# A change to a kernel

A Trainium2 kernel in Tile. Each change is traced through the code before it is run; then its result is given, and at the end why.

## The inputs

From the reference program:

~~~python
D_MODEL = 1024
BATCH = 1
SEQ = 2048
DEPTH = 1
HEAD_DIM = 64
A_Q_HEADS = 8
A_KV_HEADS = 2
A_WINDOW = 128
B_GROUPS = ((128, 1), (512, 4), (2048, 16))
B_HEADS_PER_GROUP = 8
A_WIDTH = A_Q_HEADS * HEAD_DIM
B_WIDTH = B_HEADS_PER_GROUP * HEAD_DIM
N_BRANCHES = 2
N_BUCKETS = 32
MAX_DISTANCE = 1024
REL_HEADS = A_Q_HEADS + len(B_GROUPS) * B_HEADS_PER_GROUP
PROJ_SIZES = (A_WIDTH, A_KV_HEADS * HEAD_DIM, A_KV_HEADS * HEAD_DIM,
              len(B_GROUPS) * B_WIDTH, len(B_GROUPS) * B_WIDTH, len(B_GROUPS) * B_WIDTH,
              A_WIDTH, B_WIDTH, N_BRANCHES * D_MODEL)
IN_WIDTH = sum(PROJ_SIZES)
EPS = 1e-6
NEG_INF = -1e30
kernel_name = "hybrid_gated_window_dilated_attention_block"
_drawn_inputs = setup_inputs
def setup_inputs(seed: int = 0) -> dict:
    key = jax.random.key(seed)
    ks = jax.random.split(key, 16)
    f32 = jnp.float32
    x = jax.random.normal(ks[0], (BATCH, SEQ, D_MODEL), f32)
    norm_gain = 1.0 + 0.02 * jax.random.normal(ks[1], (DEPTH, D_MODEL), f32)
    w_in = jax.random.normal(ks[2], (DEPTH, D_MODEL, IN_WIDTH), f32) * D_MODEL ** -0.5
    q_norm_a = 1.0 + 0.02 * jax.random.normal(ks[3], (DEPTH, HEAD_DIM), f32)
    k_norm_a = 1.0 + 0.02 * jax.random.normal(ks[4], (DEPTH, HEAD_DIM), f32)
    q_norm_b = 1.0 + 0.02 * jax.random.normal(ks[5], (DEPTH, HEAD_DIM), f32)
    k_norm_b = 1.0 + 0.02 * jax.random.normal(ks[6], (DEPTH, HEAD_DIM), f32)
    sink_a = 0.5 * jax.random.normal(ks[7], (DEPTH, A_Q_HEADS), f32)
    rel_bias = 0.5 * jax.random.normal(ks[8], (N_BUCKETS, REL_HEADS), f32)
    w_branch_a = jax.random.normal(ks[9], (DEPTH, A_WIDTH, D_MODEL), f32) * A_WIDTH ** -0.5
    w_branch_b = jax.random.normal(ks[10], (DEPTH, B_WIDTH, D_MODEL), f32) * B_WIDTH ** -0.5
    b_merge = 0.1 * jax.random.normal(ks[11], (DEPTH, N_BRANCHES, D_MODEL), f32)
    w_out = jax.random.normal(ks[12], (DEPTH, D_MODEL, D_MODEL), f32) * D_MODEL ** -0.5
    return {"x": x, "norm_gain": norm_gain, "w_in": w_in, "q_norm_a": q_norm_a,
            "k_norm_a": k_norm_a, "q_norm_b": q_norm_b, "k_norm_b": k_norm_b,
            "sink_a": sink_a, "rel_bias": rel_bias, "w_branch_a": w_branch_a,
            "w_branch_b": w_branch_b, "b_merge": b_merge, "w_out": w_out}
def setup_inputs(seed=0):
    import zlib
    import numpy as np
    out = dict(_drawn_inputs(seed))
    spreads = {}
    factors = {'norm_gain': 8.0,
     'q_norm_a': 8.0,
     'k_norm_a': 8.0,
     'q_norm_b': 8.0,
     'k_norm_b': 8.0,
     'sink_a': 8.0,
     'rel_bias': 3.027,
     'b_merge': 8.0}
    for name, (base, spread) in spreads.items():
        noise = np.random.default_rng([zlib.crc32(name.encode()), seed]).standard_normal(out[name].shape)
        drawn = base * np.exp(spread * noise) if base else spread * noise
        out[name] = jnp.asarray(drawn.astype(out[name].dtype))
    for name, factor in factors.items():
        out[name] = (out[name] * factor).astype(out[name].dtype)
    return out
~~~

## The kernel

This version passes the check below. Parts that the changes do not touch are left out, as marked.

~~~python
from contextlib import ExitStack
import heapq
import itertools
import numpy as np
import concourse.bass as bass
import concourse.tile as tile
from concourse import mybir
from concourse.masks import make_identity
F32 = mybir.dt.float32
F16 = mybir.dt.float16
I32 = mybir.dt.int32
AF = mybir.ActivationFunctionType
OP = mybir.AluOpType
AX = mybir.AxisListType
PSUM = bass.MemoryType.PSUM
DRAM = bass.MemoryType.DRAM
S = 2048
D = 1024
NT = S // 128
NCH = D // 128
HD = 64
EPS = 1e-6
DIL = (1, 4, 16)
# ... lines 24 to 29 stand in the diff
        us.append(("B", p, 1))
        if p == 0:
            us.append(("A", 1, 0))
        us.append(("B", p, 2))
        us.append(("B", p, 0))
    return us
UNITS = unit_order()
NU = len(UNITS)
NPAIR = 8 * NU
# ... lines 39 to 41 left out
LAGS = {'A': (-0.03, 0, 0.017, 0.174, 0.274, 0.354, 0.434), 'B': (-0.1, 0, 0.06, 0.2, 0.32, 0.42, 0.52)}
LV = {'A': 1.065, 'B': 1.743}
OUT = 0.007
A_MERGE = (0.08, 0.2, 0.501, 0.531, 1.225, 0.625)
# ... lines 46 to 66 stand in the diff
    G = nc.gpsimd
    T = nc.tensor
    es = ExitStack()
    cst = es.enter_context(tc.tile_pool(name="cst", bufs=1))
    xs = ExitStack()
    xp = xs.enter_context(tc.tile_pool(name="xp", bufs=1, side="right"))
    wp = es.enter_context(tc.tile_pool(name="wp", bufs=2))
    sm = es.enter_context(tc.tile_pool(name="sm", bufs=4))
    us = es.enter_context(tc.tile_pool(name="us", bufs=1))
    ubuf = us.tile([128, 192], F32, name="ubuf")
    ucount = [0]
    def ucol():
        ucount[0] += 1
        return ubuf[:, ucount[0] - 1:ucount[0]]
    dr = es.enter_context(tc.tile_pool(name="dr", bufs=1, space=DRAM))
    serial = itertools.count()
    idf = cst.tile([128, 128], F32, name="idf")
# ... lines 84 to 91 stand in the diff
        p = sm.tile([128, 1], F32, name="pw_p")
        V.tensor_scalar(p[:].bitcast(I32), m[:].bitcast(I32), 0x7F800000, None, OP.bitwise_and)
        r = sm.tile([128, 1], F32, name="pw_r")
        V.reciprocal(r[:], p[:])
        s = ucol()
        inv = ucol()
# ... lines 98 to 115 stand in the diff
    def w_load(u, parts=(0, 1, 2, 3)):
        if u not in wtiles:
            wtiles[u] = [raw_tile()]
        raw = wtiles[u][0]
# ... lines 120 to 136 stand in the diff
        V.tensor_scalar(p[:].bitcast(I32), p[:].bitcast(I32), 0x7F800000, None, OP.bitwise_and)
        s = ucol()
        inv = ucol()
        V.tensor_scalar(s[:], p[:], 2.0 ** 14, None, OP.mult)
        V.reciprocal(inv[:], s[:])
        return s, inv
    def w_square(u, i):
        raw = wtiles[u][0]
# ... lines 145 to 153 stand in the diff
        wtiles[u] = [raw, s, inv, wh, wl]
    def w_hi(u, i):
        n = 384 if u < NU else 256
        raw, s, inv, wh, wl = wtiles[u]
        c = slice(2 * i, 2 * i + 2)
        A.activation(wh[:, c, :n], raw[:, c, :n], AF.Copy, scale=s[:])
    def w_lo(u, i):
        n = 384 if u < NU else 256
        raw, s, inv, wh, wl = wtiles[u]
        c = slice(2 * i, 2 * i + 2)
# ... lines 164 to 169 stand in the diff
    def w_split(u):
        for i in range(4):
            w_hi(u, i)
            w_lo(u, i)
# ... lines 174 to 177 left out
    def rs_newton(a, yv, r, n, pool):
        t = sm.tile([128, 10], F32, name="rs_t")
        tv = t[:, :n]
        for i in range(3):
            if pool:
                G.tensor_tensor(tv, yv, yv, OP.mult)
                G.tensor_tensor(tv, tv, a, OP.mult)
                G.tensor_scalar(tv, tv, -0.5, 1.5, OP.mult, OP.add)
                G.tensor_tensor(r if i == 2 else yv, tv, yv, OP.mult)
                continue
            V.tensor_tensor(tv, yv, yv, OP.mult)
            V.scalar_tensor_tensor(tv, tv, -0.5, a, OP.mult, OP.mult)
            V.scalar_tensor_tensor(r if i == 2 else yv, tv, 1.5, yv, OP.add, OP.mult)
# ... lines 191 to 197 stand in the diff
    gp = main.enter_context(tc.tile_pool(name="gp", bufs=1))
    pj_p = main.enter_context(tc.tile_pool(name="pj", bufs=2, space=PSUM))
    s_p = main.enter_context(tc.tile_pool(name="sp", bufs=3, space=PSUM))
    pt_p = main.enter_context(tc.tile_pool(name="pt", bufs=1, space=PSUM))
# ... lines 202 to 205 left out
    def tproj(ps, wh, wl, c0, q, nch=NCH, XHt=XH, XLt=XL, ch0=0):
        for f in tproj_list(ps, wh, wl, c0, q, nch, XHt, XLt, ch0):
            f()
    def tproj_list(ps, wh, wl, c0, q, nch=NCH, XHt=XH, XLt=XL, ch0=0):
        n = 3 * nch
        ts = slice(512 * q, 512 * q + 512)
        out = []
        for ch in range(ch0, ch0 + nch):
            for w, xx in ((wh, XHt), (wh, XLt), (wl, XHt)):
                i = len(out)
                out.append(lambda w=w, xx=xx, ch=ch, i=i: T.matmul(
# ... lines 217 to 299 stand in the diff
        jk = sp0.tile([128, D], F16, name="jk")
# ... lines 301 to 314 stand in the diff
            cc = 4 * h + c
            T.transpose(ps[:, c, :], xts[t][:, 128 * cc:128 * cc + 128], idf[:])
    def x_hi(t, h):
        A.activation(XH[:, 4 * h:4 * h + 4, 128 * t:128 * t + 128], xps[t, h][:], AF.Copy)
# ... lines 319 to 324 stand in the diff
        m = sm.tile([128, 1], F32, name="gm")
        V.tensor_reduce(m[:], g[:], AX.X, OP.max, apply_absolute_value=True)
        s, i = pow2(m[:], f"g{b}")
# ... lines 328 to 331 left out
        V.tensor_scalar(nsig[:], s[:], -(2.0 ** 8), None, OP.mult)
        GT.append(g)
        ISIG.append(isig)
# ... lines 335 to 346 stand in the diff
        at(b + X_STEP[2], x_scale, t)
        for h in range(2):
            at(b + X_STEP[3] + X_STEP[6] * h, x_turn, t, h)
            at(b + X_STEP[4] + X_STEP[6] * h, x_hi, t, h)
            at(b + X_STEP[4] + X_STEP[6] * h + X_STEP[7], x_lo, t, h)
# ... lines 352 to 378 stand in the diff
            m()
        return pos + share
    pos = 0
    for q in range(4):
# ... lines 383 to 385 left out
        for c in range(2):
            mm, after = g_step(c, q)
# ... lines 388 to 392 left out
    wk = main.enter_context(tc.tile_pool(name="wk", bufs=2, reuse_waits="tile"))
    bp = main.enter_context(tc.tile_pool(name="bp", bufs=1, reuse_waits="tile"))
    def xclass(X, g, r):
        return X[:].rearrange("p c (j d) -> p c d j", d=DIL[g])[:, :, r, :]
    class Unit:
        def __init__(self, u):
# ... lines 399 to 409 left out
            self.shift = self.kind == "B" and self.n > 1
            self.v, self.kq, self.t, self.done = {}, {}, {}, {}
            if self.kind == "A" or self.g == 0:
                self.nm = us.tile([128, NT, self.nq], F32, name=f"nm{self.kind}", bufs=2)
# ... lines 414 to 426 stand in the diff
            b = bp.tile([128, 4, N_BIAS_A] if big else [128, 4, 128], F32, name=f"b{self.u % 2}")
            if self.kind == "A":
                self.bias = b
                nc.sync.dma_start(out=b[:], in_=bias_a[self.idx])
            else:
                self.bias = b[:].rearrange("p a b -> p (a b)")[:, :2 * N_BIAS_B].rearrange("p (a b) -> p a b", a=2)
# ... lines 433 to 449 stand in the diff
            self.nh = un.nq + un.nk
            self.ps, self.vt = {}, {}
        def matmuls(self, i):
            un, (r, c) = self.un, self.subsets[i]
            self.ps[i] = ps = pj_p.tile([128, 512], F32, name="pj")
# ... lines 455 to 662 left out
    class YPart:
        def __init__(self, chunk, q, y):
            self.chunk, self.q, self.y = chunk, q, y
        def load(self):
# ... lines 667 to 682 stand in the diff
            k = 4 * self.chunk + self.q
            V.tensor_reduce(ymx[:, k:k + 1], self.o[:], AX.X, OP.max, apply_absolute_value=True)
        def store(self):
            nc.sync.dma_start(out=ytd[self.chunk][:, 512 * self.q:512 * self.q + 512], in_=self.o[:])
# ... lines 687 to 698 stand in the diff
        sh = [128, 4, 4]
        n2, e1, e2 = (sm.tile(sh, F32, name=f"am_{k}", bufs=2) for k in "nef")
        sd = sm.tile(sh, F32, name="am_sd", bufs=2)
# ... lines 702 to 722 left out
    def b_merge_q(t, un, zz, q):
        j = un.idx
        wscs = [ws[("B", j, g)] for g in range(3)]
        nm = zz[:, :, :, :, 65]
# ... lines 727 to 749 left out
        def sums():
# ... lines 751 to 753 left out
            V.tensor_tensor(y, zz[:, 0, :, :, 0:HD], zz[:, 1, :, :, 0:HD], OP.add)
            V.tensor_tensor(y, y, zz[:, 2, :, :, 0:HD], OP.add)
            if q % 2:
# ... lines 757 to 837 stand in the diff
        u, j = divmod(t, 8)
        steps = [(f, args) for f, *args in fill.pop(t, [])]
        if u < NU:
            if j == 0:
                un = Unit(u)
                at(t + .02, un.bias_load)
                at(t + .6, un.scales)
# ... lines 845 to 859 stand in the diff
            items = [Item(un, r, b, h0) for r, b in new for h0 in ((0, 2) if un.kind == "A" else (0,))]
            for it in items:
                step = .25 if un.kind == "A" else .5
# ... lines 863 to 870 left out
        for share, f, i, args in streams:
            until(pos)
            if args is None:
                mm, after = f(i), ()
            else:
                mm, after = f(*args)
            for k, m in enumerate(mm):
                until(pos + share * k / len(mm))
                m()
            pos += share
            for k, a in enumerate(after):
# ... lines 882 to 908 stand in the diff
    rho, invb = {}, []
    bnd = ucol()
    for k, (s, inv) in enumerate(((sa, ia), (sb, ib))):
        mi = ucol()
# ... lines 913 to 918 left out
        for c in range(4 * k, 4 * k + 4):
            rho[c] = ucol()
            V.tensor_tensor(rho[c][:], rm[:], yi[c][:], OP.mult)
        iv = ucol()
# ... lines 923 to 932 stand in the diff
        raw, wh, wl = wtiles[u][0], wtiles[u][3], wtiles[u][4]
        for c in range(8):
            A.activation(wh[:, c, 256:384], raw[:, c, 256:384], AF.Copy, scale=rho[c][:])
            V.scalar_tensor_tensor(wl[:, c, 256:384], raw[:, c, 256:384], rho[c][:], wh[:, c, 256:384],
                                   OP.mult, OP.subtract)
# ... lines 938 to 951 left out
            nc.sync.dma_start(out=m[:, :, k, :], in_=mtd[:, :, k, t0:t0 + n].rearrange("c p t -> p c t"))
    br_split(NU + 1)
# ... lines 954 to 984 stand in the diff
                    w_scale(u + 1)
                elif q == 2:
# ... lines 987 to 998 stand in the diff
                m0 = raw_tile()[:].rearrange("p a b -> p (a b)").bitcast(F16).rearrange(
                    "p (c k t) -> p c k t", c=8, k=2)
# ... lines 1001 to 1003 left out
    with tc.tile_pool(name="f3", bufs=1, side="right", reuse_waits="tile") as f3:
# ... lines 1005 to 1029 left out
    half, exact = 16, 8
# ... lines 1031 to 1039 left out
def _unit_cols(kind, j, g):
# ... lines 1041 to 1044 left out
    return np.concatenate([np.arange(b + o, b + o + 128) for b in (768, 2304, 3840)])
def _rows(w):
    return w.reshape(-1, 128, w.shape[1]).transpose(1, 0, 2)
def _layout(x, norm_gain, w_in, q_norm_a, k_norm_a, q_norm_b, k_norm_b, sink_a, rel_bias,
# ... lines 1049 to 1059 stand in the diff
    bias_a = ba.transpose(2, 0, 1).reshape(2, 4, 128, N_BIAS_A).transpose(0, 2, 1, 3)
    bias_b = np.stack([tab[_bias_index(N_BIAS_B, 64, DIL[g])][:, :, 8 + 8 * g:16 + 8 * g]
                       .transpose(2, 0, 1).reshape(4, 2, 128, N_BIAS_B).transpose(0, 2, 1, 3)
# ... lines 1063 to 1070 stand in the diff
    nc = _bacc.Bacc("TRN2", target_bir_lowering=False, num_devices=1)
    arrays, args = {}, []
    for name, a in zip(_INS, _layout(**{k: np.asarray(v) for k, v in inputs.items()})):
        a = np.ascontiguousarray(a)
        arrays[f"in_{name}_dram"] = a
        args.append(nc.dram_tensor(f"in_{name}_dram", a.shape, mybir.dt.from_np(a.dtype), kind="ExternalInput").ap())
    args.append(nc.dram_tensor("out_0_dram", (S, D), F32, kind="ExternalOutput").ap())
# ... lines 1078 to 1081 left out
~~~

## The check

Each version is built for the chip and then run in the instruction-level simulator with its race detector on. The run must end, and the outputs must be finite and agree with the reference within bounds. A version can fail by a data race, a semaphore race, a deadlock, NaN or inf, wrong values, a read of memory that it has not written, or a refusal by the build. The simulator fills memory that was never written with NaN and refuses most reads of bytes that still belong to an earlier tile. Tile gives a tile its slot at its first write; tiles of one tag take their slots in the order in which the code first writes them, while other ready work may be reordered; a deadlock over slots is found when the kernel is built.

## Change 1, to the kernel above

~~~diff
--- before.py
+++ after.py
@@ -24,6 +24,9 @@
 QKE = 2.0 ** -22
 PSC = 2.0 ** 14
 VSC = 2.0 ** -20
+SX = 2.0 ** 10
+SE = S + 256
+NG = 12
 def unit_order():
     us = [("A", 0, 0)]
     for p in range(4):
@@ -46,21 +49,25 @@
 B_MERGE = (-0.037, 0.303, 0.328, 0.418, 0.583, 0.883)
 Y_PART = (-0.02, 0.834, 0.915, 1.099, 1.188)
 GATE = (0.045, 0.165, 0.255)
-W_STEP = (0.1, 0.6, 1.3, 0.469, 3.95, 0.2, 5.75, 6.48, 6.93)
+W_STEP = (0.1, 0.6, 1.3, 0.469, 3.95, 0.2, 0.45)
 W_MAX = (3.1, 3.441)
-G_MAX = (-0.44, -0.233)
-Y_MAX = (0.1, 0.2, 0.45, 0.85)
-WRAP = (0.3, 0.302, 0.582, 0.847)
+G_PREP = (5.75, 6.2, 6.7, 6.9, 7.2, 7.35, 7.5)
+N_PREP = (5.8, 6.4, 6.9)
+Y_MAX = (0.1, 0.2, 0.45)
 X_TILE = (2.42, 0.673, 0.164, 3.393)
 X_STEP = (0, 0, 2.4, 3.15, 3.481, 0.729, 0.381, 0.381, 0.231, 0.481, 0.963)
-X_GATE = (4.915, 8.075)
-X_W = (10.512, 12.774, 15.99, 9.704, 0.232)
+X_GATE = (2.0, 5.5, 10.0)
+X_W = (7.0, 10.0, 13.0, 8.0)
+FILLS = ((2, None, (2, 3, 4, 5)), (3, 0, (8, 9, 10, 11)), (4, 1, (18, 19, 20, 21)), (5, 2, (24, 25, 26, 27)),
+         (6, 3, (34, 35, 36, 37)), (7, 4, (40, 41, 42, 44)), (9, 6, (58, 59, 60, 61)), (10, 7, (64, 65, 66, 68)),
+         (11, 10, (88, 89, 90, 92)), (8, 13, (116, 116, 117, 117)))
+XT_BUFS = 14
 KQ_BUFS = 6
 VT_BUFS = 10
 PT_BUFS = 4
 N_BIAS_A = 384
 N_BIAS_B = 256
-def block_kernel(tc, x, w_units, w_gate, w_mrg, w_out, gain, qkg, sink, bias_a, bias_b, b_merge, out):
+def block_kernel(tc, x, w_units, w_gate, w_mrg, w_out, w_bra, gain, qkg, sink, bias_a, bias_b, b_merge, out):
     nc = tc.nc
     V = nc.vector
     A = nc.scalar
@@ -84,8 +91,9 @@
     make_identity(nc, idf[:])
     ones = cst.tile([128, 128], F32, name="ones")
     G.memset(ones[:], 1.0)
-    XH = xp.tile([128, NCH, S], F16, name="XH")
-    XL = xp.tile([128, NCH, S], F16, name="XL")
+    XH = xp.tile([128, NCH, SE], F16, name="XH")
+    XL = xp.tile([128, NCH, SE], F16, name="XL")
+    gn = cst.tile([128, NCH], F32, name="gn")
     def pow2(mx, name):
         m = sm.tile([128, 1], F32, name="pw_m")
         V.tensor_scalar(m[:], mx, 2.0 ** -14, None, OP.max)
@@ -98,18 +106,6 @@
         V.tensor_scalar(s[:], r[:], 2.0 ** 14, None, OP.mult)
         V.tensor_scalar(inv[:], p[:], 2.0 ** -14, None, OP.mult)
         return s, inv
-    def max_put(mx):
-        d = dr.tile([1, 128], F32, name=f"amd{next(serial)}")
-        nc.sync.dma_start(out=d[:].rearrange("o p -> p o"), in_=mx)
-        return d
-    def max_get(d):
-        row = gp.tile([128, 2, 128], F16, name="gj")[:].rearrange("p a b -> p (a b)").bitcast(F32)
-        nc.sync.dma_start(out=row, in_=d[:].broadcast_to([128, 128]))
-        return row
-    def max_row(row):
-        r = sm.tile([128, 1], F32, name="am")
-        V.tensor_reduce(r[:], row, AX.X, OP.max)
-        return r
     wtiles = {}
     def raw_tile():
         return wp.tile([128, NCH, 384], F32, name="wraw", bufs=1)
@@ -120,17 +116,23 @@
         src = w_units[u] if u < NU else w_mrg[u - NU]
         for i in parts:
             nc.sync.dma_start(out=raw[:, 2 * i:2 * i + 2, :], in_=src[:, 2 * i:2 * i + 2, :])
-    def squares(sq, raw, junk, n, parts):
-        for i in parts:
-            c = slice(2 * i, 2 * i + 2)
-            A.activation(junk[:, c, :n], raw[:, c, :n], AF.Square, accum_out=sq[:, i:i + 1])
-    def norm_sum(sq):
+    def gains(raw, c0, n):
+        v = raw[:, c0:c0 + 2, :n]
+        G.tensor_tensor(v, v, gn[:, c0:c0 + 2].unsqueeze(2).to_broadcast([128, 2, n]), OP.mult)
+    def w_gain(u, i):
+        gains(wtiles[u][0], 2 * i, 384 if u < NU else 256)
+    held = [False, True]
+    def norm_sum(sq, n=4):
+        if held[0]:
+            return None
+        held[0] = held[1]
         ps = norm_bank[0]()
-        T.matmul(ps[:, 0:4], lhsT=ones[:], rhs=sq[:], start=True, stop=True)
-        return ps
+        T.matmul(ps[:, 0:n], lhsT=ones[:], rhs=sq, start=True, stop=True)
+        return ps[:, 0:n]
     def norm_pow(ps):
+        held[0] = False
         m = sm.tile([128, 1], F32, name="wm1")
-        V.tensor_reduce(m[:], ps[:, 0:4], AX.X, OP.add)
+        V.tensor_reduce(m[:], ps, AX.X, OP.add)
         V.tensor_scalar(m[:], m[:], 2.0 ** -28, None, OP.max)
         p = sm.tile([128, 1], F32, name="pw_p")
         V.tensor_scalar(p[:].bitcast(I32), m[:].bitcast(I32), -0.5, float(0x5F3759DF), OP.mult, OP.add)
@@ -145,9 +147,14 @@
         if i == 0:
             wtiles[u] += [wp.tile([128, NCH, 384], F16, name="wh"), wp.tile([128, NCH, 384], F16, name="wl"),
                           sm.tile([128, 4], F32, name="wsq")]
-        squares(wtiles[u][3], raw, wtiles[u][2], 384 if u < NU else 256, (i,))
+        n = 384 if u < NU else 256
+        c = slice(2 * i, 2 * i + 2)
+        A.activation(wtiles[u][2][:, c, :n], raw[:, c, :n], AF.Square, accum_out=wtiles[u][3][:, i:i + 1])
     def w_sum(u):
-        wtiles[u][3] = norm_sum(wtiles[u][3])
+        ps = norm_sum(wtiles[u][3][:])
+        if ps is None:
+            return False
+        wtiles[u][3] = ps
     def w_pow(u):
         raw, wh, wl, ps = wtiles[u]
         s, inv = norm_pow(ps)
@@ -164,6 +171,7 @@
         V.scalar_tensor_tensor(wl[:, c, :n], raw[:, c, :n], s[:], wh[:, c, :n], OP.mult, OP.subtract)
     def w_scale(u):
         for i in range(4):
+            w_gain(u, i)
             w_square(u, i)
         for f in (w_sum, w_pow):
             f(u)
@@ -191,7 +199,7 @@
     zd = [dr.tile([2, S, 132], F32, name=f"zd{p}") for p in range(4)]
     ytd = [dr.tile([128, S], F32, name=f"ytd{c}") for c in range(8)]
     gtd = [dr.tile([128, S], F32, name=f"gtd{c}") for c in range(8)]
-    mgd = [dr.tile([128, S], F32, name=f"mgd{k}") for k in range(2)]
+    mgd = {k: dr.tile([128, S], F32, name=f"mgd{k}") for k in (0, 1, 12, 13, 14, 15)}
     ymx = us.tile([128, 32], F32, name="ymx")
     ys, yi = {}, {}
     main = ExitStack()
@@ -217,83 +225,98 @@
                     ps[:], lhsT=w[:, ch, c0:c0 + 128], rhs=xx[:, ch, ts], start=(i == 0), stop=(i == n - 1)))
         return out
     gw = {}
-    def g_load(c):
-        raw = gp.tile([128, NCH, 128], F32, name="graw")
-        nc.sync.dma_start(out=raw[:], in_=w_gate[c])
-        gw[c] = raw
-    def g_square(c, i):
-        raw = gw[c] if i == 0 else gw[c][0]
-        if i == 0:
-            gw[c] = [raw, sm.tile([128, 4], F32, name="wsq"), gp.tile([128, 2, 128], F16, name="gj")]
-        A.activation(gw[c][2][:], raw[:, 2 * i:2 * i + 2, :], AF.Square, accum_out=gw[c][1][:, i:i + 1])
+    def g_load(c, raw=None):
+        if raw is None:
+            raw = sp0.tile([128, NCH, 128], F32, name="graw", bufs=2)[:]
+        nc.sync.dma_start(out=raw, in_=w_gate[c])
+        gw[c] = [raw]
+    def g_gain(c, i):
+        v = gw[c][0][:, 4 * i:4 * i + 4, :]
+        G.tensor_tensor(v, v, gn[:, 4 * i:4 * i + 4].unsqueeze(2).to_broadcast([128, 4, 128]), OP.mult)
+    def g_square(c):
+        pool = gp if c > 1 else sp0
+        bufs = 1 if c > 1 else 2
+        gh = pool.tile([128, NCH, 128], F16, name="gh", bufs=bufs)
+        gl = pool.tile([128, NCH, 128], F16, name="gl", bufs=bufs)
+        sq = sm.tile([128, 1], F32, name="gsq")
+        A.activation(gh[:], gw[c][0], AF.Square, accum_out=sq[:])
+        gw[c] += [gh, gl, sq]
     def g_sum(c):
-        gw[c][1] = norm_sum(gw[c][1])
+        ps = norm_sum(gw[c][3][:], 1)
+        if ps is None:
+            return False
+        gw[c][3] = ps
     def g_pow(c):
-        raw, ps, _ = gw[c]
+        raw, gh, gl, ps = gw[c]
         s, inv = norm_pow(ps)
         ih = ucol()
-        V.tensor_scalar(ih[:], inv[:], ix[:], 0.5, OP.mult, OP.mult)
-        gw[c] = [None, None, ih, raw, s]
+        V.tensor_scalar(ih[:], inv[:], 0.5 / SX, None, OP.mult)
+        gw[c] = (gh, gl, ih, raw, s)
     def g_hi(c):
-        _, _, ih, raw, s = gw[c]
-        pool = gp if c else sp0
-        gh = pool.tile([128, NCH, 128], F16, name="gh")
-        gl = pool.tile([128, NCH, 128], F16, name="gl")
-        gw[c] = (gh, gl, ih, raw, s)
-        A.activation(gh[:], raw[:], AF.Copy, scale=s[:])
+        gh, gl, ih, raw, s = gw[c]
+        A.activation(gh[:], raw, AF.Copy, scale=s[:])
     def g_lo(c):
         gh, gl, ih, raw, s = gw[c]
-        V.scalar_tensor_tensor(gl[:], raw[:], s[:], gh[:], OP.mult, OP.subtract)
-    def g_prep(c):
-        for i in range(4):
-            g_square(c, i)
-        for f in (g_sum, g_pow, g_hi, g_lo):
-            f(c)
+        V.scalar_tensor_tensor(gl[:], raw, s[:], gh[:], OP.mult, OP.subtract)
     def g_step(c, q):
         gh, gl, ih = gw[c][:3]
+        m = None if c < 8 else 4 + c
         ps = pj_p.tile([128, 512], F32, name="pj")
+        return tproj_list(ps, gh, gl, 0, q), gate_steps(ps, c, q, ih, m)
+    def gate_steps(ps, c, q, ih, m):
         th = []
         def tanh():
             th.append(gp.tile([128, 512], F32, name="yo", bufs=3))
-            A.activation(th[0][:], ps[:], AF.Tanh, scale=ih[:])
+            if m is None:
+                A.activation(th[0][:], ps[:], AF.Tanh, scale=ih[:])
+            else:
+                i = 8 * (m % 2) + m // 2
+                A.activation(th[0][:], ps[:], AF.Tanh, bias=bmh[:, i:i + 1], scale=ih[:])
         def gate():
-            V.scalar_tensor_tensor(th[0][:], th[0][:], 1.0, ps[:], OP.add, OP.mult)
+            if m is None:
+                V.scalar_tensor_tensor(th[0][:], th[0][:], 1.0, ps[:], OP.add, OP.mult)
         def store():
-            nc.sync.dma_start(out=gtd[c][:, 512 * q:512 * q + 512], in_=th[0][:])
-        return tproj_list(ps, gh, gl, 0, q), (tanh, gate, store)
+            d = gtd[c] if m is None else mgd[m]
+            nc.sync.dma_start(out=d[:, 512 * q:512 * q + 512], in_=th[0][:])
+        return tanh, gate, store
     heap, seq = [], [0]
     def at(t, f, *args):
         seq[0] += 1
         heapq.heappush(heap, (t, seq[0], f, args))
+    now = [0.0]
     def until(t):
         while heap and heap[0][0] <= t:
-            _, _, f, args = heapq.heappop(heap)
+            now[0], _, f, args = heapq.heappop(heap)
             f(*args)
+    def chain(steps):
+        steps = sorted(steps, key=lambda e: e[0])
+        done = [0]
+        def go(k):
+            if done[0] < k or steps[k][1](*steps[k][2:]) is False:
+                at(now[0] + .04, go, k)
+            else:
+                done[0] = k + 1
+        for k, e in enumerate(steps):
+            at(e[0], go, k)
     st = ExitStack()
     sp0 = st.enter_context(tc.tile_pool(name="sp0", bufs=1))
-    gb = sp0.tile([128, D], F32, name="gb")
     qg = sp0.tile([128, 4, HD], F32, name="qg")
     snk = cst.tile([128, 8], F32, name="snk")
     nsnk = cst.tile([128, 8], F32, name="nsnk")
     bmt = cst.tile([128, 16], F32, name="bmt")
     GT, ISIG, NSIG = [], [], []
-    sx = ix = None
+    bmh = cst.tile([128, 16], F32, name="bmh")
     xts, xss, xps = {}, {}, {}
     def x_load(t):
-        xts[t] = sp0.tile([128, D], F32, name="xt", bufs=9)
+        xts[t] = sp0.tile([128, D], F32, name="xt", bufs=XT_BUFS)
         nc.sync.dma_start(out=xts[t][:], in_=x[128 * t:128 * t + 128, :])
     def small_loads():
         nc.sync.dma_start(out=qg[:], in_=qkg.broadcast_to([128, 4, HD]))
         nc.sync.dma_start(out=snk[:], in_=sink.broadcast_to([128, 8]))
         nc.sync.dma_start(out=bmt[:], in_=b_merge)
-    def gain_scale():
-        nonlocal sx, ix
-        gmx = sm.tile([128, 1], F32, name="gmx")
-        V.tensor_reduce(gmx[:], gb[:], AX.X, OP.max, apply_absolute_value=True)
-        sx, ix = pow2(gmx[:], "x")
-        V.tensor_scalar(sx[:], sx[:], 2.0 ** -5, None, OP.mult)
-        V.tensor_scalar(ix[:], ix[:], 2.0 ** 5, None, OP.mult)
-        V.tensor_scalar(gb[:], gb[:], sx[:], None, OP.mult)
+    def small_scales():
+        V.tensor_scalar(nsnk[:], snk[:], -1.0, None, OP.mult)
+        V.tensor_scalar(bmh[:], bmt[:], 0.5, None, OP.mult)
     def x_square(t):
         if t % 2 == 0:
             xss[t // 2] = [sm.tile([128, 2], F32, name="xss")]
@@ -301,14 +324,14 @@
         A.activation(jk[:], xts[t][:], AF.Square, accum_out=xss[t // 2][0][:, t % 2:t % 2 + 1])
     def x_stats(p):
         ss = xss[p][0]
-        V.tensor_scalar(ss[:], ss[:], 1.0 / D, EPS, OP.mult, OP.add)
+        V.tensor_scalar(ss[:], ss[:], 1.0 / (D * SX * SX), EPS / (SX * SX), OP.mult, OP.add)
         xss[p].append(rs_guess(ss[:], 2))
     def x_newton(p):
         ss, y = xss[p]
         xss[p] = sm.tile([128, 2], F32, name="xr")
-        rs_newton(ss[:], y, xss[p][:], 2, True)
+        rs_newton(ss[:], y, xss[p][:], 2, p > 0)
     def x_scale(t):
-        V.scalar_tensor_tensor(xts[t][:], xts[t][:], xss[t // 2][:, t % 2:t % 2 + 1], gb[:], OP.mult, OP.mult)
+        V.tensor_scalar(xts[t][:], xts[t][:], xss[t // 2][:, t % 2:t % 2 + 1], None, OP.mult)
     def x_turn(t, h):
         xps[t, h] = ps = s_p.tile([128, 4, 128], F32, name="s")
         for c in range(4):
@@ -319,6 +342,8 @@
     def x_lo(t, h):
         ts = slice(128 * t, 128 * t + 128)
         V.tensor_tensor(XL[:, 4 * h:4 * h + 4, ts], xps[t, h][:], XH[:, 4 * h:4 * h + 4, ts], OP.subtract)
+    def x_again(t, X):
+        G.tensor_copy(X[:, :, S + 128 * t:S + 128 * t + 128], X[:, :, 128 * t:128 * t + 128])
     def head_gain(b):
         g = cst.tile([128, HD], F32, name=f"g{b}")
         V.scalar_tensor_tensor(g[:], qg[:, 2 * b, :], -(HD ** -0.5), qg[:, 2 * b + 1, :], OP.mult, OP.mult)
@@ -335,12 +360,12 @@
         NSIG.append(nsig)
     def xt_time(t):
         return X_TILE[0] + X_TILE[1] * t
-    for t in range(8):
-        at(.01 * t + (.5 if t > 1 else 0), x_load, t)
-    at(.1, lambda: nc.sync.dma_start(out=gb[:], in_=gain.broadcast_to([128, D])))
-    at(X_W[4], g_load, 0)
+    for t in range(XT_BUFS):
+        at(.01 * t, x_load, t)
+    at(.015, lambda: nc.sync.dma_start(out=gn[:], in_=gain))
+    at(.035, g_load, 0)
+    at(.055, g_load, 1)
     at(.9, small_loads)
-    at(1.0, gain_scale)
     for t in range(NT):
         b = xt_time(t - t % 2) + X_STEP[5] * (t % 2)
         at(xt_time(t), x_square, t)
@@ -352,27 +377,26 @@
         if t % 2:
             at(xt_time(t) + .1, x_stats, t // 2)
             at(xt_time(t) + .2, x_newton, t // 2)
-        if t + 8 < NT:
-            at(b + X_STEP[4] + X_STEP[6] + .3, x_load, t + 8)
-    for c in range(2):
+        if t < 2:
+            for k in range(2):
+                at(b + X_STEP[4] + X_STEP[6] + X_STEP[7] + .3 + .3 * k, x_again, t, (XH, XL)[k])
+        if t + XT_BUFS < NT:
+            at(b + X_STEP[4] + X_STEP[6] + .3, x_load, t + XT_BUFS)
+    for c in range(3):
         b = X_GATE[c]
-        if c:
+        if c == 2:
             at(X_GATE[0] + 2.7, g_load, c)
-        for i in range(4):
-            at(b + .3 * i, g_square, c, i)
-        for d, f in zip((1.2, 1.4, 1.9, 2.3), (g_sum, g_pow, g_hi, g_lo)):
-            at(b + d, f, c)
+        chain([(b + .1 * i, g_gain, c, i) for i in range(2)]
+              + [(b + d, f, c) for d, f in zip((.7, 1.0, 1.3, 1.7, 2.0), (g_square, g_sum, g_pow, g_hi, g_lo))])
     at(X_W[0], w_load, 0)
-    at(X_GATE[1] + 3.0, g_load, 2)
+    steps = [(X_W[1] + 1.5, w_sum, 0), (X_W[1] + 1.7, w_pow, 0)]
     for i in range(4):
-        at(X_W[1] + .35 * i, w_square, 0, i)
-        at(X_W[2] + .35 * i, w_hi, 0, i)
-        at(X_W[2] + .35 * i + .1, w_lo, 0, i)
-    for d, f in zip((1.5, 1.7), (w_sum, w_pow)):
-        at(X_W[1] + d, f, 0)
+        steps += [(X_W[1] - .9 + .35 * i, w_gain, 0, i), (X_W[1] + .35 * i, w_square, 0, i),
+                  (X_W[2] + .35 * i, w_hi, 0, i), (X_W[2] + .35 * i + .1, w_lo, 0, i)]
+    chain(steps)
     at(X_W[3], head_gain, 0)
     at(X_W[3] + .5, head_gain, 1)
-    at(X_W[3] + .7, lambda: V.tensor_scalar(nsnk[:], snk[:], -1.0, None, OP.mult))
+    at(X_W[3] + .7, small_scales)
     def stream(pos, share, mm):
         for k, m in enumerate(mm):
             until(pos + share * k / len(mm))
@@ -414,13 +438,12 @@
         def scales(self):
             s, inv = wtiles[self.u][1:3]
             sig = sm.tile([128, 1], F32, name="sig")
-            V.tensor_tensor(sig[:], s[:], sx[:], OP.mult)
+            V.tensor_scalar(sig[:], s[:], SX, None, OP.mult)
             self.eps = ucol()
             V.tensor_tensor(self.eps[:], sig[:], sig[:], OP.mult)
             V.tensor_scalar(self.eps[:], self.eps[:], EPS * QKE, None, OP.mult)
             self.wsc = ucol()
-            V.tensor_tensor(self.wsc[:], inv[:], ix[:], OP.mult)
-            V.tensor_scalar(self.wsc[:], self.wsc[:], 2.0 ** 6, None, OP.mult)
+            V.tensor_scalar(self.wsc[:], inv[:], 2.0 ** 6 / SX, None, OP.mult)
             ws[UNITS[self.u]] = self.wsc
         def bias_load(self):
             big = self.u % 2 == 0
@@ -433,17 +456,9 @@
                 nc.sync.dma_start(out=self.bias[:], in_=bias_b[self.idx, self.g])
         def bias_scale(self):
             V.tensor_scalar(self.bias[:], self.bias[:], NSIG[self.br][:], None, OP.mult)
-    wraps = {}
-    def wrap_copy(g, r, X, k):
-        if k == 0:
-            wraps[g, r, X] = wk.tile([128, NCH, 128], F16, name="xw")
-        w, v, L = wraps[g, r, X], xclass((XH, XL)[X], g, r), S // DIL[g]
-        V.tensor_copy(w[:, :, 64 * k:64 * k + 64], v[:, :, L - 64:L] if k == 0 else v[:, :, 0:64])
     def subset(X, g, r, c, aligned):
-        if c == 0 and not aligned:
-            return wraps[g, r, X]
-        o = 0 if aligned else 64
-        return xclass((XH, XL)[X], g, r)[:, :, 128 * c - o:128 * c - o + 128]
+        o = 128 * c if aligned else (128 * c or S // DIL[g]) - 64
+        return xclass((XH, XL)[X], g, r)[:, :, o:o + 128]
     class Pair:
         def __init__(self, un, subsets):
             self.un, self.subsets = un, subsets
@@ -667,16 +682,19 @@
             self.o = gp.tile([128, 512], F32, name="yo", bufs=3)
             nc.sync.dma_start(out=self.o[:], in_=gtd[self.chunk][:, 512 * self.q:512 * self.q + 512])
         def plan(self, t):
-            for d, f in zip(Y_PART, (self.load, self.turn, self.gate, self.top, self.store)):
-                at(t + d, f)
+            steps = [(t + d, f) for d, f in zip(Y_PART, (self.load, self.turn, self.gate, self.top, self.store))]
             if self.q == 3:
-                for d, f in zip(Y_MAX, (self.max1, self.max2, self.max3, self.max4)):
-                    at(t + Y_PART[3] + d, f)
+                steps += [(t + Y_PART[3] + d, f) for d, f in zip(Y_MAX, (self.max1, self.max2, self.max3))]
+            chain(steps)
         def turn(self):
+            if held[0]:
+                return False
+            held[0] = True
             self.ps = pt_p.tile([128, 512], F32, name="pt")
             for b in range(4):
                 T.transpose(self.ps[:, 128 * b:128 * b + 128], self.y[:, b, :], idf[:])
         def gate(self):
+            held[0] = False
             V.scalar_tensor_tensor(self.o[:], self.ps[:], gw[self.chunk][2][:], self.o[:],
                                    OP.mult, OP.mult)
         def top(self):
@@ -687,12 +705,14 @@
         def max1(self):
             self.m = sm.tile([128, 1], F32, name="ym")
             V.tensor_reduce(self.m[:], ymx[:, 4 * self.chunk:4 * self.chunk + 4], AX.X, OP.max)
+            V.tensor_tensor(self.m[:], self.m[:], self.m[:], OP.mult)
         def max2(self):
-            self.m = max_put(self.m[:])
+            ps = norm_sum(self.m[:], 1)
+            if ps is None:
+                return False
+            self.m = ps
         def max3(self):
-            self.m = max_get(self.m)
-        def max4(self):
-            ys[self.chunk], yi[self.chunk] = pow2(max_row(self.m)[:], "y")
+            ys[self.chunk], yi[self.chunk] = norm_pow(self.m)
     def a_merge(t, un, za, q):
         j = un.idx
         nm, den = un.nm[:, 4 * q:4 * q + 4, :], za[:, :, :, 64]
@@ -757,81 +777,62 @@
                 YPart(4 + j, q // 2, un.y).plan(t + B_MERGE[5])
         for d, f in zip(B_MERGE, (collect, exponents, exps, factors, products, sums)):
             at(t + d, f)
-    pmx = {}
+    psq = us.tile([128, 16], F32, name="psq")
     pre = {}
-    def pre_load(k):
-        pre[k] = raw = raw_tile()
-        if k < 3:
-            for i in range(min(3, 8 - 3 * k)):
-                nc.sync.dma_start(out=raw[:, :, 128 * i:128 * i + 128], in_=w_mrg[3 * k + i, :, :, 256:384])
+    def window(u):
+        v = raw_tile()[:].rearrange("p a b -> p (a b)")
+        pre[u] = v[:, :1024].rearrange("p (a b) -> p a b", b=128), v[:, 1024:]
+    def piece_load(u, k):
+        if k < 4:
+            nc.sync.dma_start(out=pre[u][1], in_=w_bra[k])
         else:
-            h, i = divmod(k - 3, 2)
-            rv = raw[:].rearrange("p a b -> p (a b)")[:, :2048].rearrange("p (a b) -> p a b", b=512)
-            for j in range(2):
-                nc.sync.dma_start(out=rv[:, 2 * j:2 * j + 2], in_=w_out[h, :, 4 * i + 2 * j:4 * i + 2 * j + 2, :])
-    def pre_pass(k, half):
-        raw = pre[k]
-        if k < 3:
-            pre_max("ab"[half], raw[:, 4 * half:4 * half + 4, :128 * min(3, 8 - 3 * k)], AX.XY)
-        else:
-            pre_max("o", raw[:].rearrange("p a b -> p (a b)")[:, 1024 * half:1024 * half + 1024], AX.X)
-    def pre_max(nm, v, ax):
-        m = sm.tile([128, 1], F32, name="pm2")
-        V.tensor_reduce(m[:], v, ax, OP.max, apply_absolute_value=True)
-        if nm in pmx:
-            V.tensor_tensor(pmx[nm][:], pmx[nm][:], m[:], OP.max)
-        else:
-            pmx[nm] = ucol()
-            V.tensor_copy(pmx[nm][:], m[:])
-    bmh = cst.tile([128, 2], F32, name="bmh")
-    V.tensor_scalar(bmh[:], bmt[:].rearrange("p (k c) -> p c k", k=2)[:, 0, :], 0.5, None, OP.mult)
+            h, i = divmod(k - 4, 2)
+            nc.sync.dma_start(out=pre[u][1].rearrange("p (a b) -> p a b", b=512), in_=w_out[h, :, 4 * i:4 * i + 4, :])
+    def piece_square(u, k, half):
+        v = pre[u][1][:, 1024 * half:1024 * half + 1024]
+        A.activation(v, v, AF.Square, accum_out=psq[:, 2 * k + half:2 * k + half + 1])
+    scales = {}
+    def piece_sum():
+        scales[0] = norm_sum(psq[:], 16)
+        return scales[0] is not None
+    def piece_pow():
+        for k in range(3):
+            scales["abo"[k]] = norm_pow(scales[0][:, (0, 4, 8)[k]:(4, 8, 16)[k]])
     imh = ucol()
     def mg_step(q, k):
         ps = pj_p.tile([128, 512], F32, name="pj")
-        th = []
-        def tanh():
-            th.append(gp.tile([128, 512], F32, name="yo", bufs=3))
-            A.activation(th[0][:], ps[:], AF.Tanh, bias=bmh[:, k:k + 1], scale=imh[:])
-        def gate():
-            V.tensor_scalar(th[0][:], th[0][:], 0.5, 0.5, OP.mult, OP.add)
-        def store():
-            nc.sync.dma_start(out=mgd[k][:, 512 * q:512 * q + 512], in_=th[0][:])
-        return tproj_list(ps, wtiles[NU][3], wtiles[NU][4], 128 * k, q), (tanh, gate, store)
+        return tproj_list(ps, wtiles[NU][3], wtiles[NU][4], 128 * k, q), gate_steps(ps, None, q, imh, k)
     ws, fill = {}, {}
-    for u in range(NU):
+    for u in range(NU + 1):
         t = 8 * u
-        at(t + W_STEP[0], w_load, u + 1, (0, 1))
-        at(t + W_STEP[1], w_load, u + 1, (2, 3))
+        steps = [(t + W_STEP[i], w_load, u + 1, (2 * i, 2 * i + 1)) for i in range(2)]
         for i in range(4):
-            at(t + W_STEP[2] + W_STEP[3] * i, w_square, u + 1, i)
-            at(t + W_STEP[4] + W_STEP[3] * i, w_hi, u + 1, i)
-            at(t + W_STEP[4] + W_STEP[5] + W_STEP[3] * i, w_lo, u + 1, i)
-        for d, f in zip(W_MAX, (w_sum, w_pow)):
-            at(t + d, f, u + 1)
-        if 3 <= u < 10:
-            at(t + W_STEP[6], pre_load, u - 3)
-            at(t + W_STEP[7], pre_pass, u - 3, 0)
-            at(t + W_STEP[8], pre_pass, u - 3, 1)
-    for k in range(3):
-        t = 80.3 + .4 * k
-        at(t, lambda k=k: pmx.__setitem__(k, max_put(pmx["abo"[k]][:])))
-        at(t + .4, lambda k=k: pmx.__setitem__(k, max_get(pmx[k])))
-        at(t + .9, lambda k=k: pmx.__setitem__(k, pow2(max_row(pmx[k])[:], "w")))
-    for c, slots in ((2, (3, 4, 5, 6)), (3, (7, 8, 9, 10)), (4, (19, 20, 21, 22)), (5, (23, 24, 25, 26)),
-                     (6, (36, 38, 40, 42)), (7, (60, 62, 64, 66))):
-        t = slots[0]
-        if c > 2:
-            at(t - 2.0, g_load, c)
-        for i in range(4):
-            at(t - 1.5 + .15 * i, g_square, c, i)
-        for d, f in zip(G_MAX, (g_sum, g_pow)):
-            at(t + d, f, c)
-        at(t + .05, g_hi, c)
-        at(t + .2, g_lo, c)
-        for q in range(4):
-            fill.setdefault(slots[q], []).append((g_step, c, q))
+            steps += [(t + W_STEP[2] - W_STEP[6] + W_STEP[3] * i, w_gain, u + 1, i),
+                      (t + W_STEP[2] + W_STEP[3] * i, w_square, u + 1, i),
+                      (t + W_STEP[4] + W_STEP[3] * i, w_hi, u + 1, i),
+                      (t + W_STEP[4] + W_STEP[5] + W_STEP[3] * i, w_lo, u + 1, i)]
+        chain(steps + [(t + d, f, u + 1) for d, f in zip(W_MAX, (w_sum, w_pow))])
+    for c, u, slots in FILLS:
+        for q, k in enumerate(slots):
+            fill.setdefault(k, []).append((g_step, c, q))
+        if c == 2:
+            continue
+        t = 8 * u
+        at(t + G_PREP[0] - .01, window, u)
+        chain([(t + G_PREP[0], lambda u=u, c=c: g_load(c, pre[u][0]))]
+              + [(t + G_PREP[1] + .1 * i, g_gain, c, i) for i in range(2)]
+              + [(t + d, f, c) for d, f in zip(G_PREP[2:], (g_square, g_sum, g_pow, g_hi, g_lo))])
+    for k in range(8):
+        u = 3 + k
+        t = 8 * u
+        if all(w != u for _, w, _ in FILLS):
+            at(t + G_PREP[0] - .01, window, u)
+        at(t + N_PREP[0], piece_load, u, k)
+        for half in range(2):
+            at(t + N_PREP[1 + half], piece_square, u, k, half)
+    chain([(98.0, piece_sum), (98.3, piece_pow)])
     for q in range(4):
-        fill.setdefault(NPAIR + 2 * q // 2, []).extend((mg_step, q, k) for k in range(2))
+        fill.setdefault(NPAIR + q, []).extend((mg_step, q, k) for k in range(2))
     un, nxt = None, 0.0
     t = 0
     while t < NPAIR or heap or any(k >= t for k in fill):
@@ -845,15 +846,6 @@
                 at(t + .9, un.bias_scale)
             subs = [divmod(2 * j + i, un.n) for i in range(2)]
             pair = Pair(un, subs)
-            if t + 1 < NPAIR:
-                u2, j2 = divmod(t + 1, 8)
-                kind, _, g = UNITS[u2]
-                n2 = S // DIL[g] // 128
-                r2, c2 = divmod(2 * j2, n2)
-                if kind == "B" and n2 > 1 and c2 == 0:
-                    for X in range(2):
-                        for k in range(2):
-                            at(t + WRAP[2 * X + k], wrap_copy, g, r2, X, k)
             e = [t + 3.9 / (7.8 + 5.2 * len(steps)), t + 7.8 / (7.8 + 5.2 * len(steps))]
             pair.plan(e)
             new = [(r, b) for r, c in subs for b in ([c - 1] if c else []) + ([c] if c == un.n - 1 else [])]
@@ -882,27 +874,25 @@
                 at(pos + GATE[k], a)
         until(t + .999)
         if t == NPAIR - 2:
-            V.tensor_scalar(imh[:], wtiles[NU][2][:], ix[:], 0.5, OP.mult, OP.mult)
+            V.tensor_scalar(imh[:], wtiles[NU][2][:], 0.5 / SX, None, OP.mult)
         t += 1
     order.close()
     main.close()
     fin = ExitStack()
     ps_p = fin.enter_context(tc.tile_pool(name="fps", bufs=8, space=PSUM, reuse_waits="tile"))
+    held[1] = False
     norm_bank[0] = lambda: ps_p.tile([128, 512], F32, name="fps")
     wo_p = fin.enter_context(tc.tile_pool(name="wo", bufs=1, reuse_waits="tile"))
     f2s = ExitStack()
     yp = f2s.enter_context(tc.tile_pool(name="yp", bufs=1, reuse_waits="tile"))
     f2 = f2s.enter_context(tc.tile_pool(name="f2", bufs=2, reuse_waits="tile"))
-    w_load(NU + 1)
-    w_scale(NU + 1)
-    w_split(NU + 1)
     YH = yp.tile([128, 8, S], F16, name="YH")
     YL = yp.tile([128, 8, S], F16, name="YL")
-    (sa, ia), (sb, ib), (so, io) = (pmx[k] for k in range(3))
+    (sa, ia), (sb, ib), (so, io) = (scales[k] for k in "abo")
     for c in range(8):
         for q in range(4):
             ts = slice(512 * q, 512 * q + 512)
-            yg = f2.tile([128, 512], F32, name=f"fg{q % 2}", bufs=3)
+            yg = f2.tile([128, 512], F32, name=f"fg{q % 2}", bufs=2)
             nc.sync.dma_start(out=yg[:], in_=ytd[c][:, ts])
             A.activation(YH[:, c, ts], yg[:], AF.Copy, scale=ys[c][:])
             V.scalar_tensor_tensor(YL[:, c, ts], yg[:], ys[c][:], YH[:, c, ts], OP.mult, OP.subtract)
@@ -923,10 +913,13 @@
         V.tensor_tensor(iv[:], mi[:], inv[:], OP.mult)
         invb.append(iv)
     V.tensor_tensor(bnd[:], invb[0][:], invb[1][:], OP.add)
-    V.tensor_scalar(bnd[:], bnd[:], 2.0 ** 39, None, OP.mult)
+    V.tensor_scalar(bnd[:], bnd[:], 2.0 ** 31, None, OP.mult)
     s_m, i_m = pow2(bnd[:], "m")
     for k in range(2):
-        V.tensor_tensor(invb[k][:], invb[k][:], s_m[:], OP.mult)
+        V.tensor_scalar(invb[k][:], invb[k][:], s_m[:], 0.5, OP.mult, OP.mult)
+    ratio = ucol()
+    V.reciprocal(ratio[:], invb[1][:])
+    V.tensor_tensor(ratio[:], ratio[:], invb[0][:], OP.mult)
     i_o = ucol()
     V.tensor_tensor(i_o[:], i_m[:], io[:], OP.mult)
     def br_split(u):
@@ -954,31 +947,32 @@
     for dc in (1, 2, 3, 4, 5, 6, 7, 0):
         u = NU + dc
         wh, wl = wtiles[u][3:5]
-        if dc:
+        own = 0 < dc < 6
+        if own:
             im = ucol()
-            V.tensor_tensor(im[:], wtiles[u][2][:], ix[:], OP.mult)
+            V.tensor_scalar(im[:], wtiles[u][2][:], 0.5 / SX, None, OP.mult)
         for q in range(4):
             ts = slice(512 * q, 512 * q + 512)
             gs = []
             for k in range(2):
-                g = f2.tile([128, 512], F32, name=f"fg{k}", bufs=3)
-                if dc:
+                g = f2.tile([128, 512], F32, name=f"fg{k}", bufs=2)
+                if own:
                     ps = ps_p.tile([128, 512], F32, name="fps")
                     tproj(ps, wh, wl, 128 * k, q)
-                    A.activation(g[:], ps[:], AF.Sigmoid, bias=bmt[:, 8 * k + dc:8 * k + dc + 1], scale=im[:])
+                    A.activation(g[:], ps[:], AF.Tanh, bias=bmh[:, 8 * k + dc:8 * k + dc + 1], scale=im[:])
                 else:
-                    nc.sync.dma_start(out=g[:], in_=mgd[k][:, ts])
+                    nc.sync.dma_start(out=g[:], in_=mgd[2 * dc + k][:, ts])
                 gs.append(g)
             for k in range(2):
                 ps = ps_p.tile([128, 512], F32, name="fps")
                 tproj(ps, wh, wl, 256, q, 4, YH, YL, 4 * k)
-                V.scalar_tensor_tensor(gs[k][:], ps[:], invb[k][:], gs[k][:], OP.mult, OP.mult)
-            V.tensor_tensor(gs[0][:], gs[0][:], gs[1][:], OP.add)
+                V.scalar_tensor_tensor(gs[k][:], gs[k][:], 1.0, ps[:], OP.add, OP.mult)
+            V.scalar_tensor_tensor(gs[0][:], gs[0][:], ratio[:], gs[1][:], OP.mult, OP.add)
             mm = f2.tile([128, 2, 512], F16, name="mm")
-            A.activation(mm[:, 0, :], gs[0][:], AF.Copy)
-            V.tensor_tensor(mm[:, 1, :], gs[0][:], mm[:, 0, :], OP.subtract)
+            A.activation(mm[:, 0, :], gs[0][:], AF.Copy, scale=invb[1][:])
+            V.scalar_tensor_tensor(mm[:, 1, :], gs[0][:], invb[1][:], mm[:, 0, :], OP.mult, OP.subtract)
             nc.sync.dma_start(out=mtd[dc, :, :, ts], in_=mm[:])
-            if 0 < dc < 7:
+            if 0 < dc < 5:
                 if q == 0:
                     w_load(u + 1)
                 elif q == 1:
@@ -987,12 +981,13 @@
                     w_split(u + 1)
                 else:
                     br_split(u + 1)
-            elif dc == 7 and q == 0:
+            elif dc > 4 and q == 0:
+                n = (dc + 1) % 8
                 raw = raw_tile()
-                nc.sync.dma_start(out=raw[:, :, 256:384], in_=w_mrg[0, :, :, 256:384])
-                wtiles[NU] = [raw, None, None, wp.tile([128, NCH, 384], F16, name="wh"),
-                              wp.tile([128, NCH, 384], F16, name="wl")]
-                br_split(NU)
+                nc.sync.dma_start(out=raw[:, :, 256:384], in_=w_mrg[n, :, :, 256:384])
+                wtiles[NU + n] = [raw, None, None, wp.tile([128, NCH, 384], F16, name="wh"),
+                                  wp.tile([128, NCH, 384], F16, name="wl")]
+                br_split(NU + n)
             elif dc == 7 and q == 2:
                 wo_prep(0, wo_p)
             elif dc == 0 and q == 0:
@@ -1049,11 +1044,13 @@
             w_branch_a, w_branch_b, b_merge, w_out):
     w = w_in[0]
     w_units = np.stack([_rows(w[:, _unit_cols(*u)]) for u in UNITS])
-    w_gate = np.stack([_rows(w[:, 5376 + 128 * c:5504 + 128 * c]) for c in range(8)])
+    cols = [5376 + 128 * c for c in range(8)] + [6400 + 128 * c + 1024 * k for c in (6, 7) for k in range(2)]
+    w_gate = np.stack([_rows(w[:, c:c + 128]) for c in cols])
     wb = np.concatenate([w_branch_a[0], w_branch_b[0]], axis=0)
     w_mrg = np.stack([
         _rows(np.concatenate([w[:, 6400 + 128 * c:6528 + 128 * c], w[:, 7424 + 128 * c:7552 + 128 * c],
                               wb[:, 128 * c:128 * c + 128]], axis=1)) for c in range(8)])
+    w_bra = wb.reshape(4, 128, 2048)
     wo = np.stack([_rows(w_out[0][:, 512 * h:512 * h + 512]) for h in range(2)])
     tab = np.concatenate([rel_bias, np.full((1, rel_bias.shape[1]), -1e30, np.float32)], axis=0)
     ba = tab[_bias_index(N_BIAS_A, 128, 1)][:, :, :8]
@@ -1063,8 +1060,8 @@
                        for g in range(3)], axis=1)
     qkg = np.stack([q_norm_a[0], k_norm_a[0], q_norm_b[0], k_norm_b[0]])[None]
     bm = b_merge[0].reshape(2, 8, 128).transpose(2, 0, 1).reshape(128, 16)
-    return [x[0], w_units, w_gate, w_mrg, wo, norm_gain, qkg, sink_a, bias_a, bias_b, bm]
-_INS = ["x", "w_units", "w_gate", "w_mrg", "w_out", "gain", "qkg", "sink", "bias_a", "bias_b", "b_merge"]
+    return [x[0], w_units, w_gate, w_mrg, wo, w_bra, norm_gain.reshape(NCH, 128).T, qkg, sink_a, bias_a, bias_b, bm]
+_INS = ["x", "w_units", "w_gate", "w_mrg", "w_out", "w_bra", "gain", "qkg", "sink", "bias_a", "bias_b", "b_merge"]
 def kernel(**inputs):
     import concourse.bacc as _bacc
     from concourse.bass_utils import run_bass_kernel_spmd as _run
~~~

### Trace

1. Hunks in order.
- Constants SX, SE=2304, NG; new timing tuples; FILLS; XT_BUFS=14.
- XH/XL widened to SE columns; new `gn` [128,8]; `max_put/max_get/max_row` removed.
- `gains`, `w_gain` on GpSimd; `held` guards `norm_sum`/`norm_pow`.
- `mgd` becomes a dict with keys 0, 1, 12..15.
- `graw` moves from `gp` to `sp0` (2 bufs) or a raw window; `gh` carries the squares; `gate_steps` is shared.
- `chain` retries steps that return False; `x` is scaled by SX only; `x_again` copies the wrap columns; `bmh` has 16 columns.
- `wrap_copy` and tag `xw` are removed; `subset` slices the extension.
- YPart goes through `chain`; its maxima become norms.
- `psq`, `window` and `piece_*` replace `pre_*`; unit NU+1 is prepared in main.
- Tail: Tanh, `ratio`, `fg` 2 bufs, only dc 1..5 compute their own gates. The host layout gains `w_bra` and four gate columns.

2. Wrap columns. `o = 128 * c if aligned else (128 * c or S // DIL[g]) - 64`. For DIL 1, c=0: 1984..2112 of 2304. For DIL 4: 448..576, and 2304/4=576, so it ends exactly at the edge. For DIL 16, 64..192 would pass 144, but `self.shift` needs `self.n > 1` and n=1 there. Who writes columns 2048..2303? `x_again` for t=0,1 copies 128 columns each, for XH and XL, all 8 chunks. DIL 4 needs columns 0..255 in residue classes, which is both tiles. It is queued .3 (XH) and .6 (XL) after the last `x_lo` of that t. In bounds and written.

3. Scaling of x. `1.0 / (D * SX * SX)` and `EPS / (SX * SX)` give SX/rms after the rsqrt. Normalised x of about 5 becomes about 5000 in F16, below 65504. The gain now multiplies weights: `gn` comes from `norm_gain.reshape(NCH, 128).T`, matching `_rows` (partition, chunk). For u>=NU `w_gain` covers only 256 columns, so branch weights stay ungained. `wsc`, `eps`, `ih`, `im`, `imh` all use SX in place of `sx/ix`. Consistent.

4. The guard `held`. `norm_sum` returns None while held, and w_sum, g_sum, max2 and piece_sum turn that into False. `go` then reschedules at `now[0] + .04`, and later steps wait on `done[0] < k`. Can a chain hold the bank and need it again? Sum→pow (3.1→3.441), turn→gate (.834→.915) and max2→max3 each have nothing between that needs it. `piece_pow` calls `norm_pow` three times inside one function, so its early release cannot interleave. No livelock. In the tail `held[1] = False` keeps `norm_sum` in the direct `w_scale` calls from setting `held[0]`.

5. Raw slot (`wraw`, bufs=1). Unit u+1: load at t+.1/.6, gains from .85, squares 1.3..2.707, last lo at 3.95+.2+1.407=5.557. `window` at 5.74, loads 5.75/5.8, squares 6.4/6.9, `g_lo` 7.5, next load 8.1. A delay by the guard is at most a few tenths. Is a window missing for some piece? Pieces use u=3..10; FILLS supplies 3, 4, 6, 7, 10 and the `all(w != u ...)` test adds 5, 8, 9. The view is 1024+2048=3072=8*384 elements. Closed.

6. Gate tiles `gh/gl` in `gp`, 1 buffer for c>1. c=2 used in slots 2..5, c=3 squared at 6.7. c=3 ends at 12, c=4 at 14.7. c=4 ends 22, c=5 at 22.7. c=5 ends 28, c=6 at 30.7. c=6 ends 38, c=7 at 38.7. c=7 ends 45, c=9 at 54.7; that ends 62, c=10 at 62.7; that ends 69, c=11 at 86.7; that ends 93, c=8 at 110.7, used at 116/117. No tile is replaced before its last planned matmul. In `sp0`, `graw` for c=2 at 4.7 follows c=0's `g_lo` at 4.0.

7. Tile `yo`, bufs=3. A load that waits for a store queued behind it on sync would deadlock, so open tiles matter. A YPart holds one for about 1.2, or somewhat longer with a guard delay; two at once in an A merge plus one fill tile, closed .255 after its step, gives three. In the last slots, `(116,116,117,117)` and the mg pairs at 112..115 open and store in turn. The merge call times are left out, so the bound rests on the printed offsets.

8. Merge gates. c=8..11 map to m=12..15; columns are (6,0),(6,1),(7,0),(7,1); bias index `8 * (m % 2) + m // 2` gives 6, 14, 7, 15. The tail reads `mgd[2 * dc + k]` for dc 6, 7, 0: 12..15, 0, 1. All six keys are written. Stored values are plain tanh, as dc 1..5 produce; the tail applies `(g+1)*ps` and a 0.5 in `invb`. `gs0*ratio + gs1`, times `invb[1]`, equals the weighted sum. Good.

9. Norm scales. `psq` gets 16 columns by 8 pieces x 2 halves, last at 86.9, read at 98.0. Pieces 0,1 are branch a rows 0..511, so slices 0:4, 4:8 and 8:16 are right. Each chunk of y is bounded by the norm of its per-partition maxima, so one product is at most about 2^28, four chunks about 2^29; the bound 2^31 keeps m below 2^14 in F16. The weights stay about 10 or more after scaling, so hi/lo halves keep precision.

10. Tail tiles. `wtiles[NU+1]` finishes at 112+5.56 and the while loop runs on while `heap` is nonempty. dc=5,6,7 preload n=6,7,0 into new wh/wl with only columns 256:384 written, and those dc values read only `wh, wl, 256`. dc 0, 6, 7 never touch `wtiles[u][2]`, which is None. Legal and written.

11. Space. Main: +8192 for XH/XL, against xw 4096, graw 4096, gj 512 removed: about level. Startup: XH/XL 73728 + wp 36864 + gp 10240 + sp0 76800 (xt 57344, graw 8192, gh/gl 8192, qg 1024, jk 2048) = 197632, plus a few KiB of small tiles, below the roughly 208 KiB (212992) that the Trainium skill's SBUF page gives as usable. Tail: +8192 less 4096 for `fg`; `wo` sizes are left out, so that total cannot be formed. `ubuf` (192 columns): roughly 160 on the printed calls.

12. Operands. The new GpSimd instructions touch only SBUF; the PSUM page forbids GpSimd PSUM access, and none appears. `piece_square` is in place, same F32 pattern. New VectorE instructions with PSUM take one PSUM tensor each.

13. No fault found. The riskiest new access is the wrap slice at DIL 4, closed by `x_again` for t<2 and 2304/4=576. Remaining doubt is the tail space and slot cycles around `yo`. A pass is forecast.

Verdict before the run: it passes the check (chance of passing: 77 in 100).

### Result

The version passed the check.

## Why change 1 passed

A near version deadlocked:

~~~text
DeadlockException: Deadlock detected!
Tile gh_2210 (needed by I-2213, InstActivation from kernel.py::234) is waiting for a slot of tag 'gh' (without tag= or offset=, a tile's tag is its name) of pool 'gp' (bufs=1); all of that tag's slots are held by gh_544.
If the tiles on a line above must be live at the same time, raise bufs= for their tag or give some of them another tag.
  line 1054, in kernel: with tile.TileContext(nc, schedule_with_timeline_sim=True) as tc:
~~~

From that version to this one (the hunks that bear on the fault; 12 others are left out):

~~~diff
--- before.py
+++ after.py
@@ -59,6 +59,6 @@
 X_GATE = (2.0, 5.5, 10.0)
 X_W = (7.0, 10.0, 13.0, 8.0)
-FILLS = ((2, None, (3, 4, 5, 6)), (3, 0, (8, 9, 10, 11)), (4, 1, (19, 20, 21, 22)), (5, 2, (24, 25, 26, 27)),
-         (6, 3, (36, 37, 38, 39)), (7, 4, (40, 41, 42, 44)), (9, 6, (59, 60, 61, 62)), (10, 7, (64, 65, 66, 68)),
+FILLS = ((2, None, (2, 3, 4, 5)), (3, 0, (8, 9, 10, 11)), (4, 1, (18, 19, 20, 21)), (5, 2, (24, 25, 26, 27)),
+         (6, 3, (34, 35, 36, 37)), (7, 4, (40, 41, 42, 44)), (9, 6, (58, 59, 60, 61)), (10, 7, (64, 65, 66, 68)),
          (11, 10, (88, 89, 90, 92)), (8, 13, (116, 116, 117, 117)))
 XT_BUFS = 14
~~~

The easiest place to break is the single `gp` slot of tag `gh` (and `gl`) that every gate chunk after 1 takes in turn. `g_square` makes the tile's first write, `A.activation(gh[:], gw[c][0], AF.Square, ...)`, at 8u + 6.7 from `G_PREP`. The previous chunk must have its last matmul written before that. `FILLS` ensures it: chunk 2 ends with slot 5 and chunk 3 squares at 6.7; chunk 4 ends at 22 against 22.7; chunk 6 at 38 against 38.7; chunk 9 at 62 against 62.7.

The near version's `FILLS` used slots up to 6, 22, 39 and 62 for those chunks. There the next Square stands in the code before some of the older tile's matmuls; for chunk 7 (38.7) slot 39 comes wholly after it. The message shows it: `gh_2210`, needed by `I-2213, InstActivation`, waits for tag `gh` of `gp` (bufs=1), held by `gh_544`. The pair is likely chunks 3 and 2. The waits that close the cycle are not printed.

The rule, from the message and the check's statement: a tile takes its slot at first write, so the holder's remaining reads must not come to depend on work behind that write.

On a chip. No chip run of this version is shown, and a pass in the simulator leaves that open.

The trace in hindsight. The forecast was right. Step 6 decided it: it counted all nine handovers of the one-buffer `gh` slot, and each recounts correctly, including 5 then 6.7, 22 then 22.7, 38 then 38.7 and 62 then 62.7. Step 7 rested on left-out merge call times, step 11 left the tail space open, and its roughly 160 `ubuf` columns is an estimate; the pass settles these for the build and the simulator only. Step 13 named the wrap slice as riskiest, whereas the place where the near version broke was step 6's, with a margin of 0.7 of a slot here.

To carry over. When a schedule of timed steps shares a one-buffer tag, list for each handover the last use of the old tile and the first write of the new one in code order, and require the use to come first.
